# A change to a kernel

A Trainium2 kernel in raw Bass. Each change is traced through the code before it is run; then its result is given, and at the end why.

## The inputs

From the reference program:

~~~python
D_MODEL = 1024
BATCH = 1
SEQ = 1024
DEPTH = 1
DEC_BATCH = 1
DEC_SEQ = 64
PAST_LEN = 512
CHUNK = 64
D_MIX = D_MODEL
RW_WIDTH = D_MIX // 2
RW_HD = 64
RW_HEADS = RW_WIDTH // RW_HD
RW_W_RANK = 64
RW_A_RANK = 64
RW_G_RANK = 128
RW_COLS = 3 * RW_WIDTH + RW_W_RANK + RW_A_RANK + RW_G_RANK
RW_GN_EPS = 64e-5
DA_WIDTH = D_MIX - RW_WIDTH
DA_HEADS = 4
DA_HD = 64
DA_VD = 2 * DA_HD
DA_COLS = 3 * DA_WIDTH
DA_SCALE = 1.0 / math.sqrt(DA_HD)
ROT_DIM = DA_HD // 4
ROPE_THETA = 500000.0
Q_BLOCK = 128
IN_COLS = RW_COLS + DA_COLS
PEER_HEADS = 8
PEER_NKEYS = 128
PEER_N = PEER_NKEYS * PEER_NKEYS
PEER_DK = 256
PEER_HALF = PEER_DK // 2
PEER_TOPK = 16
PEER_BLOCK = 128
LN_EPS = 1e-5
ALPHA = (2.0 * DEPTH) ** 0.25
BETA = (8.0 * DEPTH) ** -0.25
kernel_name = 'hymba_rwkv7_diffattn_peer_stream_step'
~~~

The reference program's inputs, by name, type and shape:

~~~text
x_prompt: float32 [1, 1024, 1024]
x_sample: float32 [1, 64, 1024]
cache_k: float32 [1, 1, 512, 4, 128]
cache_v: float32 [1, 1, 512, 4, 128]
state_wkv: float32 [1, 1, 8, 64, 64]
state_shift: float32 [1, 1, 1, 1792]
ln_in_g: float32 [1024]
ln_in_b: float32 [1024]
w_in: float32 [1, 1024, 3328]
shift_mu: float32 [1, 1792]
rw_w0: float32 [1, 512]
rw_w2: float32 [1, 64, 512]
rw_a0: float32 [1, 512]
rw_a2: float32 [1, 64, 512]
rw_g2: float32 [1, 128, 512]
rw_kk: float32 [1, 512]
rw_ka: float32 [1, 512]
rw_rk: float32 [1, 8, 64]
rw_lnx_g: float32 [1, 512]
rw_lnx_b: float32 [1, 512]
da_lq1: float32 [1, 64]
da_lk1: float32 [1, 64]
da_lq2: float32 [1, 64]
da_lk2: float32 [1, 64]
da_subln_g: float32 [1, 128]
w_out: float32 [1, 1024, 1024]
ln1_g: float32 [1, 1024]
ln1_b: float32 [1, 1024]
peer_wq: float32 [1, 1024, 2048]
peer_subkeys: float32 [1, 8, 2, 128, 128]
peer_u: float32 [1, 16384, 1024]
peer_v: float32 [1, 16384, 1024]
ln2_g: float32 [1, 1024]
ln2_b: float32 [1, 1024]
~~~

## The kernel

This version passes the check below. Parts that the changes do not touch are left out, as marked.

~~~python
from contextlib import ExitStack
import math
import numpy as np
import concourse.bass as bass
from concourse import mybir
F32 = mybir.dt.float32
I32 = mybir.dt.int32
U32 = mybir.dt.uint32
ALU = mybir.AluOpType
ACT = mybir.ActivationFunctionType
AX = mybir.AxisListType
P = 128
D = 1024
KT = D // P
SEQ, DEC, PAST = 1024, 64, 512
CH = 64
HD = 64
RW = 512
NJ = RW // P
RW_COLS = 1792
DA = 512
ROT = 16
THETA = 500000.0
DA_SCALE = HD ** -0.5
LAM_INIT = 0.8 - 0.6 * math.exp(-0.3 * 0)
ALPHA = 2.0 ** 0.25
LN_EPS, GN_EPS = 1e-5, 64e-5
DECAY = -math.exp(-0.5)
PH, NK, TOPK = 8, 128, 16
SLOTS = PH * TOPK
SEG = 256
NCH = SEG // CH
NT = SEG // P
PIECE = 4
HALVES = 2
ROWS = HALVES * PIECE
BESIDE = 20
QUAD = 32
EIGHTH = 8
MU, W0, A0, KKW, KAW, RKW, LXG, LXB, SHIFT, SUBG = 0, 14, 18, 22, 26, 30, 34, 38, 42, 56
NPAR = 57
ROW_A, ROW_B = 4, 12
NCAND = ROW_A * TOPK + ROW_B * 4
NBLOCK = P + HD + 2 * P + 2 * CH + CH + 6 * CH + SEG + TOPK + QUAD + NPAR + 4 * HD
LOW = -3.0e38
class Segment:
    def __init__(self, n, sample, start, width):
        self.n, self.sample, self.start, self.width = n, sample, start, width
        self.rows = min(width, P)
        self.tiles = (width + P - 1) // P
        self.chunks = width // CH
        self.last = sample or start + width == SEQ
        self.past = PAST if sample else start
        self.first_tile = n * NT
        self.pos = (SEQ if sample else start)
SEGMENTS = [Segment(i, False, i * SEG, SEG) for i in range(SEQ // SEG)] + [Segment(SEQ // SEG, True, 0, DEC)]
TILES = [(s, t) for s in SEGMENTS for t in range(s.tiles)]
def main_steps(s):
    steps = [("embed", s, 0)]
    for j in range(NJ):
        steps += [("rwkv", s, j), ("levels", s, j), ("chunks", s, j)]
    steps += [("project", s, 0), ("query", s, 0)]
    steps += [("topk", s, t) for t in range(s.tiles)]
    return steps
def maps(s, t):
    return [(0, 1)] if s.past + t * P + s.rows <= 512 else [(0,), (1,)]
def stage(name, n, parts):
    out = [[((chain, x[0]), x[1], x[2]) for x in cuts(kind, s)] for chain, kind, s, j in parts]
    all_u, all_v = (sum(x[i] for y in out for x in y) for i in (1, 2))
    u, v = BUDGET[name]
    return [[(x[0], x[1] / all_u * u / n, x[2] / all_v * v / n) for x in y] for y in out]
def merged(s):
    out = stage("embed", 1, [("main", "embed", s, 0)])[0]
    for j in range(NJ):
        *r, a = stage("pair", 1, [("main", k, s, j) for k in ("rwkv", "levels", "chunks")] + [("attn", "attn", s, j)])
        r = [x for y in r for x in y]
        late = len(r) - 4
        places = [0, 1, 2, 3] + [3 + (late - 3) * (i + 1) // (len(a) - 4) for i in range(len(a) - 4)]
        for i, x in enumerate(r):
            out.append(x)
            out += [y for y, at in zip(a, places) if at == i]
    out += stage("project", 1, [("main", "project", s, 0)])[0] + stage("query", 1, [("main", "query", s, 0)])[0]
    return out + [x for t in range(s.tiles) for x in stage("topk", s.tiles, [("main", "topk", s, t)])[0]]
def folds(g):
    return P // TILES[g][0].rows
def u_slots(g):
    return SLOTS // folds(g)
def u_pieces(g):
    return u_slots(g) // PIECE
def u_before(g):
    return sum(u_pieces(x) for x in range(g))
def v_pieces(g):
    return TILES[g][0].rows // PIECE
def v_token(g, q, n):
    quads = TILES[g][0].rows // QUAD
    k = q * PIECE + n
    return k % quads, k // quads
def pieces_before(g):
    return sum(v_pieces(x) for x in range(g))
def fills(g):
    return QUAD // EIGHTH
def block_pieces(g):
    return v_pieces(g) // fills(g)
STEPS = {"main": [x for s in SEGMENTS for x in main_steps(s)], "attn": [("attn", s, j) for s in SEGMENTS for j in range(NJ)]}
BUDGET = {"embed": (0.065, 0.09), "pair": (0.67 / NJ, 0.54 / NJ), "project": (0.135, 0.055), "query": (0.085, 0.13), "topk": (0.045, 0.185)}
# ... lines 106 to 146 left out
def alternate(g):
    us = [("u", g, (q, part)) for q in range(u_pieces(g)) for part in range(2)] if g < len(TILES) else []
    vs = [("v", g - 1, (q, c)) for q in range(v_pieces(g - 1)) for c in range(2)]
    out, n = [], BESIDE if us else 0
    for i in range(n):
        out += us[i * len(us) // n:(i + 1) * len(us) // n] + vs[2 * i:2 * i + 2]
    return [("open", g, None)] + out + vs[2 * n:] + [("close", g, None)]
def ring_homes():
    wide_from = pieces_before(len(TILES) - 2) + BESIDE
    times = [0, 0, u_before(len(TILES)) // 2, u_before(len(TILES)) // 2]
    last, homes = [None] * 4, []
    for n in range(pieces_before(len(TILES))):
        half = n % 2 if n < wide_from else (n - wide_from) % 4
        times[half] += 1
        homes.append((half, times[half], last[half]))
        last[half] = n
    return homes
# ... lines 164 to 180 left out
    def __init__(self, eng, own):
        self.eng, self.own, self.seen, self.made = eng, own, {}, 0
    def next(self, sem, n=1):
        self.seen[sem.name] = self.seen.get(sem.name, 0) + n
        self.eng.wait_ge(sem, self.seen[sem.name])
    def rounds(self, sem, n=1):
        if self.seen.get(sem.name, 0):
            self.eng.wait_ge(sem, self.seen[sem.name])
        self.seen[sem.name] = self.seen.get(sem.name, 0) + n
    def link(self, ins):
        self.made += 1
        ins.then_inc(self.own, 1)
        self.eng.wait_ge(self.own, self.made)
    def told(self, ins, sem):
        ins.then_inc(sem, 1)
        self.next(sem)
def build(nc, ins, outs):
# ... lines 198 to 200 left out
    with ctx:
        def sb(name, shape, dt=F32):
            return ctx.enter_context(nc.sbuf_tensor(name, shape, dt))
        def sem(name):
            return ctx.enter_context(nc.semaphore(name))
        h_d = nc.dram_tensor("h_scratch", (SEG, D), F32, kind="Internal").ap()
        h1_d = nc.dram_tensor("h1_scratch", (len(TILES) * P, D), F32, kind="Internal").ap()
        kt_d = nc.dram_tensor("keys_scratch", (NJ, P, SEQ), F32, kind="Internal").ap()
        block_in = sb("block_in", [P, NBLOCK])
        at = [0]
        def part(*shape):
            n = int(np.prod(shape))
            a = block_in[:, at[0]:at[0] + n]
            at[0] += n
            if len(shape) == 2:
                a = a.rearrange("p (a b) -> p a b", b=shape[1])
            return a
# ... lines 218 to 227 left out
        par = part(NPAR)
# ... lines 229 to 238 left out
        lora_wa = sb("lora_wa", [P, RW])
        lora_g = sb("lora_g", [P, RW])
        rope = sb("rope", [P, len(TILES), ROT])
        ln2 = sb("ln2", [P, 2, D])
        hT = sb("hT", [P, KT, SEG])
        mixT = sb("mixT", [P, KT, SEG])
        wts = sb("wts", [P, 2, KT, 3 * P])
        wl_al = sb("wl_al", [P, SEG])
        gate_in = sb("gate_in", [P, SEG])
# ... lines 248 to 263 left out
        ARENA = 12880
        arena = sb("arena", [P, ARENA])
        top = [0]
        def carve(*shape):
            n = int(np.prod(shape))
            a = arena[:, top[0]:top[0] + n]
            top[0] += n
            assert top[0] <= ARENA, top[0]
            if len(shape) == 1:
                return a
            names = "abcd"[:len(shape)]
            kw = {c: v for c, v in zip(names[1:], shape[1:])}
            return a.rearrange(f"p ({' '.join(names)}) -> p {' '.join(names)}", **kw)
        top[0] = 3000
        ln_mix = carve(2, D)
        top[0] = 0
        st1 = carve(2, 6)
        mv1 = carve(2)
        sd1 = carve(1)
        raw2 = carve(2, SEG + 1)
        dif = carve(SEG)
        assert top[0] <= 3000
        top[0] = 3000 + 2 * D
        x_in = carve(NT, D)
        top[0] = 0
        raw = carve(3, SEG + 1)
        delta = carve(SEG)
        lw = carve(SEG)
        cum = carve(SEG)
        cumx = carve(SEG)
        a_t = carve(SEG)
        dec_x = carve(SEG)
        dec_n = carve(SEG)
        kk = carve(SEG)
        early_end = top[0]
        top[0] = 0
        joins = carve(5, NCH, CH)
        xm = carve(NCH, CH)
        zs = carve(NCH, CH)
        tok = carve(3, NCH, CH)
        yraw = carve(SEG)
        assert top[0] <= early_end
        top[0] = early_end
        rkv = carve(3, SEG)
        g_t = carve(SEG)
        dec_i = carve(SEG)
        sq = carve(SEG)
# ... lines 311 to 341 left out
        top[0] = 0
# ... lines 343 to 347 left out
        top[0] = 3000
# ... lines 349 to 359 left out
        top[0] = 0
        cand = carve(2, NCAND)
        hot = carve(SLOTS, TOPK)
        top[0] = 8900
# ... lines 364 to 367 left out
        top[0] = 9600
        lam_work = carve(HD)
        pm = ctx.enter_context(nc.psum_tensor("pm", [P, 6, 512], F32))
        pacc = ctx.enter_context(nc.psum_tensor("pacc", [P, 2, 512], F32))
# ... lines 372 to 382 left out
        S = {n: sem(n) for n in names}
# ... lines 384 to 386 left out
        PER_SEG_MAIN = 2 + NJ
        def enter(eng, me, kind, s, j):
            place = {"embed": 0, "rwkv": 1 + j, "attn": 1, "project": 1 + NJ}[kind]
            attn = NJ * s.n + {"embed": 0, "rwkv": 0, "attn": j, "project": NJ}[kind]
            for other in ("sp", "act", "pe", "dve"):
                if other != me:
                    eng.wait_ge(S["bar_" + other], PER_SEG_MAIN * s.n + place + 1)
                    if attn:
                        eng.wait_ge(S["abar_" + other], attn)
        def leave(eng, me, chain="main"):
            eng.drain().then_inc(S[("abar_" if chain == "attn" else "bar_") + me], 1)
        def landed(q):
            return 16 * (q // HALVES + 1)
        homes = ring_homes()
        def v_row(half, k):
            row = half % HALVES * PIECE + k
            return (ring_v[:, row, :], s_v[row]) if half < HALVES else (ring_u[:, row, :], s_u[row])
        def interleave(mixing, u_part, v_part, extra):
            for kind, g, arg in order:
                if kind == "mix":
                    assert next(mixing[arg[0]]) == arg[1]
                elif kind == "u":
                    u_part(g, *arg)
                elif kind == "v":
                    v_part(g, *arg)
                else:
                    extra(kind, g)
            assert all(next(x, None) is None for x in mixing.values())
        def score_map(s, t, c):
            nk = s.past + t * P + s.rows
            if len(maps(s, t)) == 1:
                return pm[0:s.rows, 3 + c, 0:nk]
            return pm[0:s.rows, 3:5, :].rearrange("p a n -> p (a n)")[:, 0:nk]
        def sl(s, t):
            return slice(t * P, t * P + s.rows)
        def cols(s, c):
            return slice(c * CH, c * CH + CH)
        def halves():
            return (slice(0, HD), slice(HD, P))
        def x_rows(s, t):
            src = ins["x_sample"] if s.sample else ins["x_prompt"]
            return src[0, s.start + t * P:s.start + t * P + s.rows, :]
        def column(k, x):
            return wts[:, k % 2, :, x * P:(x + 1) * P]
        def queries(j):
            return range(3 * j, min(3 * j + 3, 2 * PH))
        def set_width(kind, j):
            if kind == "embed":
                return 2 * P
            return P * len(queries(j)) if kind == "q" else 2 * P if (kind, j) == ("out", 2) else 3 * P
        SETS = []
        for s in SEGMENTS:
            SETS.append(("embed", 0))
            for j in range(NJ):
                SETS += [("rwkv", j), ("attn", j)]
            SETS += [("out", i) for i in range(3)] + [("q", i) for i in range(6)]
        PER_SEG = 2 * NJ + 1 + 9
        def set_number(kind, s, j):
            base = s.n * PER_SEG
            return base + {"embed": 0, "rwkv": 1 + 2 * j, "attn": 2 + 2 * j, "out": 2 * NJ + 1 + j,
                           "q": 2 * NJ + 4 + j}[kind]
        def weights_in(k):
            return 16 * (k // 2 + 1)
        @block.sync
        def _(sp):
            tl = Tally(sp, None)
            loaded = [0]
            def load_set(k):
                if k < len(SETS):
                    n = set_width(*SETS[k])
                    src = ins["sets"][k % PER_SEG, :, 0:KT * n].rearrange("p (k n) -> p k n", n=n)
                    sp.dma_start(wts[:, k % 2, :, 0:n], src).then_inc(S[f"w{k % 2}"], 16)
# ... lines 459 to 466 left out
            for kind, s, j in sp_steps:
                out_k, out_v = (k_s, v_s) if s.sample else (k_p, v_p)
                if kind == "embed":
# ... lines 470 to 477 left out
                    if s.n == 0:
                        load_set(0)
                        load_set(1)
                        sp.dma_start(lora_wa[0:64, :], ins["rw_w2"][0]).then_inc(S["late_in"], 16)
                        sp.dma_start(lora_wa[64:128, :], ins["rw_a2"][0]).then_inc(S["late_in"], 16)
                        sp.dma_start(lora_g[:, :], ins["rw_g2"][0]).then_inc(S["late_in"], 16)
                        sp.dma_start(rope[:, :, :], ins["rope"].rearrange("p (t c) -> p t c", c=ROT)).then_inc(S["late_in"], 16)
                        sp.dma_start(state[:, 1, :, :], ins["state"].rearrange("p (j v) -> p j v", j=NJ)).then_inc(S["late_in"], 16)
                        for i, name in enumerate(("ln2_g", "ln2_b")):
                            sp.dma_start(ln2[:, i, :], ins[name][0].partition_broadcast(P)).then_inc(S["late_in"], 16)
                    for t in range(s.tiles):
                        tl.next(S["h_ready"])
# ... lines 490 to 507 left out
                elif kind == "attn":
# ... lines 509 to 524 left out
                    if not s.sample:
                        sp.dma_start(kt_d[j, :, s.past:s.past + s.width], keysT[:, s.past:s.past + s.width]).then_inc(S["kt_stored"], 16)
                        tl.next(S["kt_stored"], 16)
                    sp.sem_inc(S["abar_sp"], 1)
# ... lines 529 to 566 left out
            def gather(table, out, index, landing):
                pool.indirect_dma_start(out=out, out_offset=None, in_=table,
                                        in_offset=bass.IndirectOffsetOnAxis(ap=index.bitcast(U32), axis=0)).then_inc(landing, 16)
            def u_piece(g, q):
                seg, t = TILES[g]
                n = u_before(g) + q
                if n >= HALVES:
                    pool.wait_ge(S["u_used"], n - HALVES + 1)
                for k in range(PIECE):
                    row, slot = n % HALVES * PIECE + k, q * PIECE + k
                    gather(ins["peer_u"][0], ring_u[:, row, :], idx[:, seg.n % 2, t, slot:slot + 1], s_u[row])
# ... lines 578 to 591 left out
            def store(g):
                seg, t = TILES[g]
                pool.wait_ge(S["y_ready"], g + 1)
                r = slice(seg.start + t * P, seg.start + t * P + seg.rows)
                pool.dma_start((y_s if seg.sample else y_p)[0, r, :], h1[0:seg.rows, g % 3, :]).then_inc(S["y_stored"], 16)
# ... lines 597 to 615 left out
        def _(act):
# ... lines 617 to 623 left out
            def u_part(g, q, part):
                pass
            def spread_block(g, b):
                n, quads = sum(fills(x) for x in range(g)) + b, TILES[g][0].rows // QUAD
                if n >= 2:
                    act.wait_ge(S["v_summed"], pieces_before(g) + (b - 1) * block_pieces(g if b > 0 else g - 1))
                    gone = n - 2 - sum(fills(x) for x in range(g - 1)) if b < 2 else b - 2
                    old = TILES[g - 1][0].rows // QUAD if b < 2 else quads
                    tl.link(act.activation(diagonal(n % 2, old, gone), zeros[:, 0:old * EIGHTH].rearrange("p (a b) -> p a b", b=EIGHTH), ACT.Copy))
                src = wgt_t[:, 0:quads * QUAD].rearrange("p (a b) -> p a b", b=QUAD)[:, :, b * EIGHTH:(b + 1) * EIGHTH]
                act.activation(diagonal(n % 2, quads, b), src, ACT.Copy).then_inc(S["spread_ready"], 1)
            def diagonal(half, quads, b):
                block = spread_w[:, half, 0:quads, :, :].rearrange("p a t m -> p a (t m)")
                return block[:, :, b * EIGHTH:b * EIGHTH + (EIGHTH - 1) * (QUAD + 1) + 1:QUAD + 1]
            def v_part(g, q, c):
                k, left = divmod(q, block_pieces(g))
                if c == 0 and left == 0 and 1 <= k < fills(g) - 1:
                    spread_block(g, k + 1)
            def extra(kind, g):
# ... lines 643 to 648 left out
                elif kind == "close":
# ... lines 650 to 652 left out
                    if g > 0:
                        rows = TILES[g - 1][0].rows
                        tl.next(S["mv2s"])
                        act.activation(sd2[0:rows, :], mv2[0:rows, 1:2], ACT.Sqrt, bias=eps_ln[0:rows, :]).then_inc(S["sd2s"], 1)
            def mixing(steps):
                for kind, s, j in steps:
                    if kind == "embed":
                        enter(act, "act", kind, s, j)
                        for t in range(s.tiles):
                            tl.next(S["mv"])
                            act.activation(sd1[0:s.rows], mv1[0:s.rows, 1:2], ACT.Sqrt, bias=eps_ln[0:s.rows, :]).then_inc(S["sd"], 1)
                            for i in range(2):
                                tl.next(S["t_full"])
                                act.activation(hT[:, 4 * i:4 * i + 4, sl(s, t)],
                                               pm[:, i, :].rearrange("p (k n) -> p k n", n=P)[:, :, 0:s.rows],
                                               ACT.Copy).then_inc(S["t_read"], 1)
                            yield "tile"
                        for x in range(2):
                            tl.next(S["lora_full"])
                            act.activation(raw2[:, x, 1:1 + s.width], pm[:, 2 + x, 0:s.width], ACT.Copy).then_inc(S["lora_read"], 1)
                        yield "lora"
                        tl.next(S["lora_mixed"])
                        act.activation(wl_al[0:64, 0:s.width], wl_al[0:64, 0:s.width], ACT.Tanh)
                        act.activation(gate_in[:, 0:s.width], gate_in[:, 0:s.width], ACT.Sigmoid)
                        leave(act, "act")
                        yield "end"
                    elif kind == "rwkv":
                        enter(act, "act", kind, s, j)
                        w = s.width
                        for x in (1, 0, 2):
                            tl.next(S["raw_full"])
                            act.activation(raw[:, x, 1:1 + w], pm[:, x, 0:w], ACT.Copy).then_inc(S["raw_read"], 1)
                        tl.next(S["lo_full"])
                        act.activation(lw[:, 0:w], pm[:, 1, 0:w], ACT.Sigmoid, bias=par[:, W0 + j:W0 + j + 1]).then_inc(S["lo_sig"], 1)
                        tl.next(S["lo_full"])
                        act.activation(a_t[:, 0:w], pm[:, 0, 0:w], ACT.Sigmoid, bias=par[:, A0 + j:A0 + j + 1]).then_inc(S["lo_sig"], 1)
                        tl.next(S["lo_full"])
                        act.activation(g_t[:, 0:w], pm[:, 2, 0:w], ACT.Copy).then_inc(S["lo_sig"], 1)
                        yield "raw"
                        yield "shifted"
                        tl.next(S["cum_ready"])
                        act.activation(dec_i[:, 0:w], cum[:, 0:w], ACT.Exp)
                        act.activation(dec_n[:, 0:w], cum[:, 0:w], ACT.Exp, scale=-1.0)
                        act.activation(dec_x[:, 0:w], cumx[:, 0:w], ACT.Exp).then_inc(S["exps"], 1)
                        tl.next(S["n2_full"])
                        act.activation(nrm[:, 0:w], pm[:, 0, 0:w], ACT.Sqrt).then_inc(S["nrm_ready"], 1)
                        yield "decay"
                        yield "grams"
                        tl.next(S["tok_full"])
                        act.activation(tok[:, 0:2, 0:s.chunks, :],
# ... lines 703 to 707 left out
                    elif kind == "levels":
                        for l in range(1, 6):
                            tl.next(S["z_full"])
                            act.activation(zs[:, 0:s.chunks, :], pm[:, 1, 0:s.width].rearrange("p (c n) -> p c n", n=CH),
                                           ACT.Copy).then_inc(S["z_read"], 1)
                            if l < 5:
                                tl.next(S["xm_full"])
                                act.activation(xm[:, 0:s.chunks, :], pm[:, 2, 0:s.width].rearrange("p (c n) -> p c n", n=CH),
                                               ACT.Copy).then_inc(S["x_ready"], 1)
                            tl.next(S["xz_full"])
                            act.activation(xt[:, 0:s.chunks, :], pm[:, 0, 0:s.width].rearrange("p (c n) -> p c n", n=CH),
                                           ACT.Copy).then_inc(S["xt_ready"], 1)
                            yield "level"
                    elif kind == "chunks":
# ... lines 722 to 737 left out
                        tl.next(S["var_full"])
                        act.activation(nrm[:, 0:w], pm[:, 1, 0:w], ACT.Sqrt, bias=eps_gn[:, :]).then_inc(S["ysd"], 1)
                        if s.last:
                            tl.next(S["out_full"])
                            act.activation(s_out, pm[:, 0, 0:HD], ACT.Copy).then_inc(S["out_read"], 1)
                        leave(act, "act")
                        yield "variance"
                        yield "end"
                    elif kind == "attn":
# ... lines 747 to 753 left out
                        for t in range(s.tiles):
                            tl.next(S["qkT_full"])
                            bank = 5 - 2 * t
                            act.activation(qT[:, sl(s, t)], pm[:, bank, 0:s.rows], ACT.Copy).then_inc(S["qkT_read"], 1)
                            act.activation(keysT[:, s.past + t * P:s.past + t * P + s.rows], pm[:, bank, P:P + s.rows],
                                           ACT.Copy).then_inc(S["qkT_read"], 1)
                        yield "rope"
                        for t in range(s.tiles):
# ... lines 762 to 785 left out
                            tl.link(act.activation(o_sq[0:r], o_s[0:r], ACT.Square, accum_out=ss[0:r]))
                            act.activation(rms[0:r], ss[0:r], ACT.Sqrt, bias=eps_ln[0:r, :], scale=1.0 / P).then_inc(S["rms_ready"], 1)
                            yield "probs"
                            tl.next(S["oT_full"])
                            act.activation(mixT[:, NJ + j, sl(s, t)], pm[:, 4, P:P + r], ACT.Copy, scale=sub_scale[:, :]).then_inc(S["oT_read"], 1)
                            yield "out"
                        leave(act, "act", "attn")
                        yield "end"
                    elif kind == "project":
# ... lines 795 to 797 left out
                        for t in range(s.tiles):
                            tl.next(S["mv"])
                            act.activation(sd3[0:s.rows], mv3[0:s.rows, 1:2], ACT.Sqrt, bias=eps_ln[0:s.rows, :]).then_inc(S["sd"], 1)
                            for i in range(2):
                                tl.next(S["t_full"])
# ... lines 803 to 806 left out
                    elif kind == "query":
                        for c in range(2 * PH):
                            tl.next(S["q_full"])
                            if c >= 2:
                                act.wait_ge(S["qs_full"], s.n * 2 * PH + c - 1)
                            act.activation(qsT[:, c % 2, 0:s.width], pm[:, c % 2, 0:s.width], ACT.Copy).then_inc(S["q_read"], 1)
                            if c % 4 == 3:
                                act.wait_ge(S["qs_full"], s.n * 2 * PH + c + 1)
# ... lines 815 to 844 left out
        def _(pe):
# ... lines 846 to 848 left out
            pe.sem_inc(S["bar_pe"], 1)
            def dense(out, lhs, rhs):
                for k in range(KT):
                    x = pe.matmul(out, lhs(k), rhs(k), start=(k == 0), stop=(k == KT - 1))
                return x
            def transpose_tile(s, t, src, bank):
                for i in range(2):
                    if t > 0:
                        tl.next(S["t_read"])
                    for k in range(4):
                        x = pe.transpose(pm[:, bank + i, k * P:k * P + s.rows], src[0:s.rows, t, (4 * i + k) * P:(4 * i + k + 1) * P],
                                         ident[0:s.rows, 0:s.rows])
                    x.then_inc(S["t_full"], 1)
            def per_head(bank, col, width, lhs, rhs, start=True, stop=True):
                for h in halves():
                    x = pe.matmul(pm[h, bank, col:col + width], lhs[h], rhs[h], start=start, stop=stop, skip_group_check=True)
                return x
            def keep_block(bank, w, old):
                for h in halves():
                    pe.matmul(pm[h, bank, 0:w], ident[h, h], old[h].rearrange("p c n -> p (c n)")[:, 0:w], start=True, stop=False,
                              skip_group_check=True)
            def u_part(g, q, part):
                pass
            def v_part(g, q, c):
                n = pieces_before(g) + q
                b, left = divmod(q, block_pieces(g))
                blocks = sum(fills(x) for x in range(g)) + b
                if c == 0 and left == 0:
                    pe.wait_ge(S["spread_ready"], blocks + 1)
                half, times, before = homes[n]
# ... lines 879 to 890 left out
            def extra(kind, g):
                if kind == "open" and g > 0:
                    rows = TILES[g - 1][0].rows
                    if g > 1:
                        pe.wait_ge(S["f_read"], g - 1)
                    pe.wait_ge(S["weight_ready"], g)
                    if folds(g - 1) == 1:
                        x = pe.transpose(pacc[:, 0, 0:rows], wgt[0:rows, :], ident[0:rows, 0:rows])
                    else:
                        for h in halves():
                            x = pe.matmul(pacc[h, 0, 0:rows], wgt[h, 0:u_slots(g - 1)], ident[h, h], start=True, stop=True, skip_group_check=True)
                    x.then_inc(S["weight_turned"], 1)
            def mixing(steps):
                for kind, s, j in steps:
                    if kind == "embed":
                        enter(pe, "pe", kind, s, j)
                        k0 = set_number("embed", s, 0)
                        for t in range(s.tiles):
                            tl.next(S["h_ready"])
                            transpose_tile(s, t, x_in, 0)
                            yield "tile"
                        tl.next(S["t_read"], 2)
                        pe.wait_ge(S[f"w{k0 % 2}"], weights_in(k0))
                        for x in range(2):
                            dense(pm[:, 2 + x, 0:s.width], lambda k: column(k0, x)[:, k, :], lambda k: hT[:, k, 0:s.width]
                                  ).then_inc(S["lora_full"], 1)
                        leave(pe, "pe")
                        yield "lora"
                        yield "end"
                    elif kind == "rwkv":
                        enter(pe, "pe", kind, s, j)
                        w = s.width
                        k0 = set_number("rwkv", s, j)
                        if s.n == 0 and j == 0:
                            pe.wait_ge(S["late_in"], 16 * 7)
                        pe.wait_ge(S[f"w{k0 % 2}"], weights_in(k0))
                        for x in (1, 0, 2):
                            dense(pm[:, x, 0:w], lambda k: column(k0, x)[:, k, :], lambda k: hT[:, k, 0:w]).then_inc(S["raw_full"], 1)
                        c = slice(j * P, (j + 1) * P)
                        for bank, m, x in ((1, lora_wa[0:64, c], wl_al[0:64, 0:w]), (0, lora_wa[64:128, c], wl_al[64:128, 0:w]),
                                           (2, lora_g[:, c], gate_in[:, 0:w])):
                            tl.next(S["raw_read"])
                            pe.matmul(pm[:, bank, 0:w], m, x, start=True, stop=True).then_inc(S["lo_full"], 1)
                        yield "raw"
                        tl.next(S["sq_ready"])
                        tl.next(S["lo_sig"], 3)
                        pe.matmul(pm[:, 0, 0:w], ones2[:, :], sq[:, 0:w], start=True, stop=True).then_inc(S["n2_full"], 1)
                        yield "shifted"
                        yield "decay"
                        tl.next(S["kr_ready"])
                        tl.next(S["nrm_ready"])
                        for c in range(s.chunks):
                            x = per_head(1, c * P, P, bt[:, cols(s, c)], kr[:, c].rearrange("p a t -> p (a t)"))
# ... lines 944 to 986 left out
                    elif kind == "chunks":
# ... lines 988 to 1005 left out
                            x = per_head(0, SEG + c * CH, CH, us, lt_ab[:, c, 1, :], False, True)
                            if c == s.chunks - 1:
                                x.then_inc(S["y_full"], 1)
                            yield "state"
                        tl.next(S["st_new"])
                        w = s.width
                        tl.next(S["y_read"])
                        pe.matmul(pm[:, 2, 0:w], mean2[:, :], yraw[:, 0:w], start=True, stop=True).then_inc(S["mean_full"], 1)
                        if s.last:
                            for h in halves():
                                x = pe.matmul(pm[h, 0, 0:HD], st[h], ident[h, h], start=True, stop=True)
                            x.then_inc(S["out_full"], 1)
                        yield "mean"
                        tl.next(S["ysq_ready"])
                        pe.matmul(pm[:, 1, 0:w], mean2[:, :], sq[:, 0:w], start=True, stop=True).then_inc(S["var_full"], 1)
                        leave(pe, "pe")
                        yield "variance"
                        yield "end"
                    elif kind == "attn":
                        enter(pe, "pe", kind, s, j)
                        k0 = set_number("attn", s, j)
                        pe.wait_ge(S[f"w{k0 % 2}"], weights_in(k0))
                        for t in range(s.tiles):
                            dense(pm[0:s.rows, 3 + t, 0:3 * P], lambda k: hT[:, k, sl(s, t)],
                                  lambda k: wts[:, k0 % 2, k, :]).then_inc(S["qkv_full"], 1)
                        yield "qkv"
                        for t in range(s.tiles):
                            tl.next(S["roped"])
                            for n in range(2):
                                x = pe.transpose(pm[:, 5 - 2 * t, n * P:n * P + s.rows], qk[0:s.rows, t, n * P:(n + 1) * P],
# ... lines 1036 to 1041 left out
                        for t in range(s.tiles):
# ... lines 1043 to 1045 left out
                            for which in maps(s, t):
                                if which == (1,):
                                    tl.next(S["half_ready"])
                                for c in which:
                                    hc = halves()[c]
                                    for n in range(0, nk, 512):
                                        m = min(512, nk - n)
                                        bank = 3 + (c if len(which) > 1 else n // 512)
                                        x = pe.matmul(pm[0:r, bank, 0:m], qT[hc, sl(s, t)], keysT[hc, n:n + m], start=True, stop=True)
                                x.then_inc(S["sc_full"], 1)
# ... lines 1056 to 1076 left out
                    elif kind == "project":
                        enter(pe, "pe", kind, s, j)
                        for i in range(3):
                            k0 = set_number("out", s, i)
                            pe.wait_ge(S[f"w{k0 % 2}"], weights_in(k0))
                            for n in range(3 * i, min(3 * i + 3, KT)):
                                for t in range(s.tiles):
# ... lines 1084 to 1093 left out
                    elif kind == "query":
                        def query(c):
                            k0 = set_number("q", s, c // 3)
                            if c % 3 == 0:
                                pe.wait_ge(S[f"w{k0 % 2}"], weights_in(k0))
                            dense(pm[:, c % 2, 0:s.width], lambda k: column(k0, c % 3)[:, k, :], lambda k: hT[:, k, 0:s.width]
                                  ).then_inc(S["q_full"], 1)
# ... lines 1101 to 1139 left out
        def _(v):
# ... lines 1141 to 1155 left out
            def layer_norm(x, stats, mv, sd, r, gain, said, dev, ready):
                for i in range(2):
                    tl.link(v.bn_stats(stats[0:r, i, :], x[:, i * 512:(i + 1) * 512]))
                tl.told(v.bn_aggr(mv[0:r], stats[0:r].rearrange("p a b -> p (a b)")), said)
                tl.next(dev)
                tl.link(v.reciprocal(sd[0:r], sd[0:r]))
                tl.link(v.tensor_scalar(x, x, mv[0:r, 0:1], sd[0:r], ALU.subtract, ALU.mult))
                tl.link(v.tensor_tensor(x, x, gain[0:r, 0, :], ALU.mult))
                tl.told(v.tensor_tensor(x, x, gain[0:r, 1, :], ALU.add), ready)
            def shift(dst, src, w, mu, kept, tmp):
                tl.link(v.tensor_copy(src[:, 0:1], kept))
                tl.link(v.tensor_tensor(tmp[:, 0:w], src[:, 0:w], src[:, 1:w + 1], ALU.subtract))
                tl.link(v.scalar_tensor_tensor(dst, tmp[:, 0:w], mu, src[:, 1:w + 1], ALU.mult, ALU.add))
                tl.link(v.tensor_copy(kept, src[:, w:w + 1]))
            def u_part(g, q, part):
                n = u_before(g) + q
                for k in range(part * PIECE // 2, (part + 1) * PIECE // 2):
                    row, slot = n % HALVES * PIECE + k, q * PIECE + k
                    v.wait_ge(s_u[row], landed(n))
                    x = v.tensor_tensor_reduce(ring_u[:, row, :], ring_u[:, row, :], h1[:, g % 3, :], 1.0, 0.0, ALU.mult, ALU.add,
                                               dots[:, slot:slot + 1])
                if part == 1:
                    x.then_inc(S["u_used"], 1)
            def v_part(g, q, c):
                pass
# ... lines 1181 to 1201 left out
            def mixing(steps):
                for kind, s, j in steps:
                    if kind == "embed":
# ... lines 1205 to 1211 left out
                        which = 1 if s.sample else 0
                        for x, dst in enumerate((wl_al, gate_in)):
                            tl.next(S["lora_read"])
                            shift(dst[:, 0:s.width], raw2[:, x, :], s.width, par[:, MU + 12 + x:MU + 13 + x], prev[:, which, 12 + x:13 + x], dif)
                        v.drain().then_inc(S["lora_mixed"], 1)
                        leave(v, "dve")
                        yield "end"
                    elif kind == "rwkv":
                        enter(v, "dve", kind, s, j)
                        w = s.width
                        which = 1 if s.sample else 0
                        R, K, V = (rkv[:, x, 0:w] for x in range(3))
                        if s.n == 0 and j == 0:
                            v.wait_ge(S["late_in"], 16 * 7)
                        def chunked(x):
                            return x.rearrange("p (c t) -> p c t", t=CH)
                        yield "raw"
                        for x in (1, 0, 2):
                            tl.next(S["raw_read"])
                            c = 4 * x + j
                            shift(rkv[:, x, 0:w], raw[:, x, :], w, par[:, MU + c:MU + c + 1], prev[:, which, c:c + 1], delta)
                            if x == 1:
                                tl.link(v.tensor_scalar(kk[:, 0:w], K, par[:, KKW + j:KKW + j + 1], None, ALU.mult))
                                tl.told(v.tensor_tensor(sq[:, 0:w], kk[:, 0:w], kk[:, 0:w], ALU.mult), S["sq_ready"])
                        yield "shifted"
                        tl.next(S["lo_sig"])
                        tl.link(v.tensor_scalar(lw[:, 0:w], lw[:, 0:w], DECAY, None, ALU.mult))
                        tl.link(v.tensor_tensor_scan(cum[:, 0:w], restart[:, 0:w], lw[:, 0:w], 0.0, ALU.mult, ALU.add))
                        tl.told(v.tensor_tensor(cumx[:, 0:w], cum[:, 0:w], lw[:, 0:w], ALU.subtract), S["cum_ready"])
                        tl.next(S["lo_sig"], 2)
                        tl.link(v.tensor_scalar(delta[:, 0:w], a_t[:, 0:w], par[:, KAW + j:KAW + j + 1], one_minus_ka[:, j:j + 1], ALU.mult, ALU.add))
                        tl.link(v.tensor_tensor(K, K, delta[:, 0:w], ALU.mult))
                        tl.link(v.scalar_tensor_tensor(rkk[:, 0:w], K, par[:, RKW + j:RKW + j + 1], R, ALU.mult, ALU.mult))
                        yield "decay"
                        tl.next(S["nrm_ready"])
                        tl.link(v.tensor_scalar(nrm[:, 0:w], nrm[:, 0:w], 1e-12, None, ALU.max))
                        tl.link(v.reciprocal(nrm[:, 0:w], nrm[:, 0:w]))
                        tl.link(v.tensor_tensor(kk[:, 0:w], kk[:, 0:w], nrm[:, 0:w], ALU.mult))
                        tl.link(v.scalar_tensor_tensor(sq[:, 0:w], kk[:, 0:w], -1.0, a_t[:, 0:w], ALU.mult, ALU.mult))
                        tl.next(S["exps"])
                        tl.link(v.tensor_tensor(kr[:, 0:s.chunks, 0, :], chunked(kk[:, 0:w]), chunked(dec_x[:, 0:w]), ALU.mult))
# ... lines 1253 to 1255 left out
                        n = s.chunks
                        def gram(bank, width):
                            return pm[:, bank, 0:n * width].rearrange("p (c t) -> p c t", t=width)
                        mask = causal[:, :, :].rearrange("p a t -> p (a t)")[:, None, :].to_broadcast([P, n, P])
                        yield "grams"
# ... lines 1261 to 1388 left out
                        def flat(x):
                            return x[0:r].rearrange("p h k -> p (h k)")
# ... lines 1391 to 1417 left out
def top16(v, tl, x, work, values, places):
    tl.link(v.max(values[:, 0:8], x))
    tl.link(v.max_index(places[:, 0:8], values[:, 0:8], x))
    tl.link(v.match_replace(work, values[:, 0:8], x, LOW))
    tl.link(v.max(values[:, 8:16], work))
    tl.link(v.max_index(places[:, 8:16], values[:, 8:16], work))
_INS = ['x_prompt', 'x_sample', 'ln_in_g', 'ln_in_b', 'rw_w2', 'rw_a2', 'rw_g2', 'ln1_g', 'ln1_b', 'peer_u', 'peer_v',
        'ln2_g', 'ln2_b']
_OUTS = [(1, 1024, 1024), (1, 64, 1024), (1, 1, 1024, 4, 128), (1, 1, 1024, 4, 128), (1, 1, 8, 64, 64),
         (1, 1, 1, 1792), (1, 1, 64, 4, 128), (1, 1, 64, 4, 128), (1, 1, 8, 64, 64), (1, 1, 1, 1792)]
def rope_tables():
    half = ROT // 2
    pos = np.concatenate([np.arange(SEQ), PAST + np.arange(DEC)]).astype(np.float32)
    inv = np.power(np.float32(THETA), -np.arange(half, dtype=np.float32) * np.float32(2.0 / ROT)).astype(np.float32)
    ang = pos[:, None] * inv[None, :]
    both = np.concatenate([np.cos(ang), np.sin(ang)], 1).astype(np.float32)
    out = np.zeros((len(TILES) * P, ROT), np.float32)
    out[0:SEQ + DEC] = both
    return np.ascontiguousarray(out.reshape(len(TILES), P, ROT).transpose(1, 0, 2).reshape(P, -1))
def weight_sets(inputs):
    w_in, w_out, w_q = (np.asarray(inputs[n])[0] for n in ("w_in", "w_out", "peer_wq"))
    sets = [w_in[:, 3 * RW:3 * RW + 2 * P]]
    for j in range(NJ):
        sets.append(np.concatenate([w_in[:, x * RW + j * P:x * RW + (j + 1) * P] for x in range(3)], 1))
        sets.append(np.concatenate([w_in[:, RW_COLS + x * DA + j * P:RW_COLS + x * DA + (j + 1) * P] for x in range(3)], 1))
    sets += [w_out[:, 3 * P * i:3 * P * (i + 1)] for i in range(3)]
    sets += [w_q[:, 3 * P * i:3 * P * (i + 1)] for i in range(6)]
    out = np.zeros((len(sets), P, KT * 3 * P), np.float32)
    for i, w in enumerate(sets):
        out[i, :, 0:KT * w.shape[1]] = w.reshape(KT, P, -1).transpose(1, 0, 2).reshape(P, -1)
    return out
def constants():
    p = np.arange(P)[:, None]
    t = np.arange(CH)[None, :]
    r = p % CH
    same = (p // HD == np.arange(P)[None, :] // HD).astype(np.float32)
    causal = [(t > r), (t >= r)]
    first = (t // 2 * 2 + 1 == r) & (t % 2 == 0)
    lower = [(r // (2 * w) == t // (2 * w)) & (r % (2 * w) < w) & (t % (2 * w) >= w) for w in (1 << l for l in range(6))]
    restart = np.ones((P, SEG)) * (np.arange(SEG) % CH != 0)
    parts = [np.eye(P), r == t, same, same / HD] + causal + [first] + lower
    parts += [restart, np.ones((P, 1)) * np.arange(TOPK), np.zeros((P, QUAD))]
    return [np.asarray(x, np.float32) for x in parts]
def parameters(inputs):
    names = ("shift_mu", "rw_w0", "rw_a0", "rw_kk", "rw_ka", "rw_rk", "rw_lnx_g", "rw_lnx_b", "state_shift", "da_subln_g")
    cols = [np.asarray(inputs[n]).reshape(-1, P).T for n in names]
    return cols + [np.broadcast_to(np.asarray(inputs[n]).reshape(1, HD), (P, HD)) for n in ("da_lq1", "da_lk1", "da_lq2", "da_lk2")]
def kernel(**inputs):
# ... lines 1466 to 1469 left out
    for name in _INS:
        arrays[f"in_{name}"] = np.ascontiguousarray(inputs[name])
        ins[name] = nc.dram_tensor(f"in_{name}", arrays[f"in_{name}"].shape, F32, kind="ExternalInput").ap()
# ... lines 1473 to 1478 left out
    for name, x in laid.items():
        arrays[f"in_{name}"] = np.ascontiguousarray(x, dtype=np.float32)
        ins[name] = nc.dram_tensor(f"in_{name}", arrays[f"in_{name}"].shape, F32, kind="ExternalInput").ap()
    outs = [nc.dram_tensor(f"out_{i}", shape, F32, kind="ExternalOutput").ap() for i, shape in enumerate(_OUTS)]
# ... lines 1483 to 1486 left out
~~~

## The check

Each version is built for the chip and then run in the instruction-level simulator with its race detector on. The run must end, and the outputs must be finite and agree with the reference within bounds. A version can fail by a data race, a semaphore race, a deadlock, NaN or inf, wrong values, a read of memory that it has not written, or a refusal by the build. The simulator fills memory that was never written with NaN and refuses most reads of bytes that still belong to an earlier tile. The race detector takes semaphore waits and drains, with what follows from them, as order. Queue order serves between TensorE's matmuls and transposes, except in the row-tile case below; on another engine it does not order a compute instruction's write after an earlier compute instruction's read, whatever the distance. It also counts as data races, when nothing orders them, two engines on one PSUM bank and 32-partition quadrant, reads included; two matmuls from different row tiles of one tiling mode into one bank and quadrant; and two Pool instructions in which different Q7 cores both read or both write the same 16 partitions, the cores being counted from each operand's start partition. A wait on an engine's compute instruction covers its earlier compute instructions. Most reads of SBUF or PSUM bytes last written under another tensor's name are refused, padding included.

## Change 1, to the kernel above

~~~diff
--- before.py
+++ after.py
@@ -280,9 +280,10 @@
         st1 = carve(2, 6)
         mv1 = carve(2)
         sd1 = carve(1)
+        top[0] = 4200
         raw2 = carve(2, SEG + 1)
         dif = carve(SEG)
-        assert top[0] <= 3000
+        assert top[0] <= 3000 + 2 * D
         top[0] = 3000 + 2 * D
         x_in = carve(NT, D)
         top[0] = 0
@@ -426,6 +427,7 @@
         def x_rows(s, t):
             src = ins["x_sample"] if s.sample else ins["x_prompt"]
             return src[0, s.start + t * P:s.start + t * P + s.rows, :]
+        RAW = ((1, 0), (2, 2), (0, 1))
         def column(k, x):
             return wts[:, k % 2, :, x * P:(x + 1) * P]
         def queries(j):
@@ -677,17 +679,17 @@
                         leave(act, "act")
                         yield "end"
                     elif kind == "rwkv":
+                        w = s.width
+                        for x, bank in RAW:
+                            tl.next(S["raw_full"])
+                            act.activation(raw[:, x, 1:1 + w], pm[:, bank, 0:w], ACT.Copy).then_inc(S["raw_read"], 1)
                         enter(act, "act", kind, s, j)
-                        w = s.width
-                        for x in (1, 0, 2):
-                            tl.next(S["raw_full"])
-                            act.activation(raw[:, x, 1:1 + w], pm[:, x, 0:w], ACT.Copy).then_inc(S["raw_read"], 1)
                         tl.next(S["lo_full"])
-                        act.activation(lw[:, 0:w], pm[:, 1, 0:w], ACT.Sigmoid, bias=par[:, W0 + j:W0 + j + 1]).then_inc(S["lo_sig"], 1)
+                        act.activation(lw[:, 0:w], pm[:, 0, 0:w], ACT.Sigmoid, bias=par[:, W0 + j:W0 + j + 1]).then_inc(S["lo_sig"], 1)
                         tl.next(S["lo_full"])
-                        act.activation(a_t[:, 0:w], pm[:, 0, 0:w], ACT.Sigmoid, bias=par[:, A0 + j:A0 + j + 1]).then_inc(S["lo_sig"], 1)
+                        act.activation(a_t[:, 0:w], pm[:, 2, 0:w], ACT.Sigmoid, bias=par[:, A0 + j:A0 + j + 1]).then_inc(S["lo_sig"], 1)
                         tl.next(S["lo_full"])
-                        act.activation(g_t[:, 0:w], pm[:, 2, 0:w], ACT.Copy).then_inc(S["lo_sig"], 1)
+                        act.activation(g_t[:, 0:w], pm[:, 1, 0:w], ACT.Copy).then_inc(S["lo_sig"], 1)
                         yield "raw"
                         yield "shifted"
                         tl.next(S["cum_ready"])
@@ -900,6 +902,10 @@
                         for h in halves():
                             x = pe.matmul(pacc[h, 0, 0:rows], wgt[h, 0:u_slots(g - 1)], ident[h, h], start=True, stop=True, skip_group_check=True)
                     x.then_inc(S["weight_turned"], 1)
+            def raw_row(s, j, x, bank):
+                k = set_number("rwkv", s, j)
+                pe.wait_ge(S[f"w{k % 2}"], weights_in(k))
+                dense(pm[:, bank, 0:s.width], lambda n: column(k, x)[:, n, :], lambda n: hT[:, n, 0:s.width]).then_inc(S["raw_full"], 1)
             def mixing(steps):
                 for kind, s, j in steps:
                     if kind == "embed":
@@ -918,17 +924,17 @@
                         yield "lora"
                         yield "end"
                     elif kind == "rwkv":
+                        w = s.width
+                        if j == 0:
+                            if s.n == 0:
+                                pe.wait_ge(S["late_in"], 16 * 7)
+                            tl.next(S["lora_read"], 2)
+                            for x, bank in RAW:
+                                raw_row(s, j, x, bank)
                         enter(pe, "pe", kind, s, j)
-                        w = s.width
-                        k0 = set_number("rwkv", s, j)
-                        if s.n == 0 and j == 0:
-                            pe.wait_ge(S["late_in"], 16 * 7)
-                        pe.wait_ge(S[f"w{k0 % 2}"], weights_in(k0))
-                        for x in (1, 0, 2):
-                            dense(pm[:, x, 0:w], lambda k: column(k0, x)[:, k, :], lambda k: hT[:, k, 0:w]).then_inc(S["raw_full"], 1)
                         c = slice(j * P, (j + 1) * P)
-                        for bank, m, x in ((1, lora_wa[0:64, c], wl_al[0:64, 0:w]), (0, lora_wa[64:128, c], wl_al[64:128, 0:w]),
-                                           (2, lora_g[:, c], gate_in[:, 0:w])):
+                        for bank, m, x in ((0, lora_wa[0:64, c], wl_al[0:64, 0:w]), (2, lora_wa[64:128, c], wl_al[64:128, 0:w]),
+                                           (1, lora_g[:, c], gate_in[:, 0:w])):
                             tl.next(S["raw_read"])
                             pe.matmul(pm[:, bank, 0:w], m, x, start=True, stop=True).then_inc(S["lo_full"], 1)
                         yield "raw"
@@ -1015,11 +1021,22 @@
                             for h in halves():
                                 x = pe.matmul(pm[h, 0, 0:HD], st[h], ident[h, h], start=True, stop=True)
                             x.then_inc(S["out_full"], 1)
+                        elif j + 1 < NJ:
+                            raw_row(s, j + 1, *RAW[0])
                         yield "mean"
                         tl.next(S["ysq_ready"])
                         pe.matmul(pm[:, 1, 0:w], mean2[:, :], sq[:, 0:w], start=True, stop=True).then_inc(S["var_full"], 1)
                         leave(pe, "pe")
+                        if not s.last and j + 1 < NJ:
+                            raw_row(s, j + 1, *RAW[1])
                         yield "variance"
+                        if j + 1 < NJ:
+                            if s.last:
+                                tl.next(S["out_read"])
+                                raw_row(s, j + 1, *RAW[0])
+                                raw_row(s, j + 1, *RAW[1])
+                            tl.next(S["ysd"])
+                            raw_row(s, j + 1, *RAW[2])
                         yield "end"
                     elif kind == "attn":
                         enter(pe, "pe", kind, s, j)
@@ -1226,7 +1243,7 @@
                         def chunked(x):
                             return x.rearrange("p (c t) -> p c t", t=CH)
                         yield "raw"
-                        for x in (1, 0, 2):
+                        for x, bank in RAW:
                             tl.next(S["raw_read"])
                             c = 4 * x + j
                             shift(rkv[:, x, 0:w], raw[:, x, :], w, par[:, MU + c:MU + c + 1], prev[:, which, c:c + 1], delta)
~~~

### Trace

1. Hunks in order.
 - Arena: `raw2` and `dif` move from column 15 to column 4200; the assert moves to 3000 + 2*D.
 - `RAW = ((1, 0), (2, 2), (0, 1))` pairs a row x with a PSUM bank.
 - ScalarE `rwkv`: the three copies into `raw` now run before `enter`; the lo banks become 0, 2, 1.
 - TensorE: new `raw_row` (waits weights, writes a bank, increments `raw_full`). For j == 0 it runs after `lora_read`, before `enter`. For later j it runs inside `chunks` of j-1: RAW[0] beside the mean, RAW[1] after `leave`, RAW[2] after a new wait on `ysd`; in last segments RAW[0] waits on `out_read`.
 - VectorE: `shift` loops over `RAW`, in the same x order but (1, 2, 0).

2. Arena sums. `raw2` takes 2*257 = 514 columns, 4200 to 4714; `dif` ends at 4970. `ln_mix` covers 3000 to 5048 and `x_in` starts at 5048, so the assert holds. Is `ln_mix` still being read when ScalarE writes `raw2`? That write follows `lora_full`, which follows the transposes of every tile, which follow `h_ready`, the last result of each layer norm. The gain reads are over. `ln_mix` already lies under `rkv` (2819 onward), so it cannot have survived from segment to segment before either; its load is in left-out lines. No fault is shown here.

3. ScalarE writes `raw` (columns 0 to 771) before `enter`. At j == 0 what lies there is `st1`, `mv1` and `sd1` in columns 0 to 15. Their last VectorE use is before `h_ready`, which TensorE waits for before the matmuls that lead to `raw_full`. The old `raw2` would have been under these writes too, and the move takes it away. Closed.

4. At j+1 the bytes under `raw` are `joins[0]` to `joins[3]` in part (0 to 1280). TensorE's reads of them in `levels` come earlier on its queue than the raw matmul, and `raw_full` covers earlier TensorE instructions. `yraw` is at 2560 to 2816, outside `raw`. VectorE's chunk code is left out, so its own late use of `joins` cannot be settled.

5. Banks at j == 0. The embed step leaves banks 2 and 3 with the lora product, which ScalarE reads, incrementing `lora_read` twice a segment. TensorE's `tl.next(S["lora_read"], 2)` asks 2, 4, 6, 8, 10, equal to the increments. Banks 0 and 1 were drained by `tl.next(S["t_read"], 2)`. Closed by those two lines.

6. The lo matmuls: RAW order reads banks 0, 2, 1, and the lo matmuls write banks 0, 2, 1, each after one `raw_read`. ScalarE then reads 0 as `lw`, 2 as `a_t`, 1 as `g_t`, matching `lora_wa[0:64]`, `lora_wa[64:128]`, `lora_g`. VectorE takes K, V, R in the order that ScalarE writes x = 1, 2, 0. All consistent. `n2` then writes bank 0 after `tl.next(S["lo_sig"], 3)`.

7. RAW[0] on bank 0 in `chunks`: it follows `st_new` and `y_read`, so y in bank 0 has been read. RAW[1] on bank 2 follows `ysq_ready`, which comes after the mean is used. Other accesses there are partly in left-out lines.

8. RAW[2] on bank 1. TensorE writes the variance: `pe.matmul(pm[:, 1, 0:w], mean2[:, :], sq[:, 0:w], ...).then_inc(S["var_full"], 1)`. ScalarE reads it with `act.activation(nrm[:, 0:w], pm[:, 1, 0:w], ACT.Sqrt, ...).then_inc(S["ysd"], 1)`. Does `tl.next(S["ysd"])` hold RAW[2] until that read? The increment is made for every j, four a segment. The wait sits under `if j + 1 < NJ:`, so TensorE's tally advances three a segment.
 - Segment 0: j = 0, 1, 2 wait for 1, 2, 3; the reads give 1, 2, 3. Correct. At j = 3 ScalarE makes it 4 and TensorE counts nothing.
 - Segment 1, j = 0: the read will make 5; TensorE waits for 3 + 1 = 4, already met by segment 0.
 - Segment 3, j = 0: the read makes 13; the wait is for 10.
 - Segment 4, j = 2: the read makes 19; the wait is for 15.
 Printed TensorE code has no other use of `ysd`.

9. Does anything else order it? Between the variance matmul and RAW[2] TensorE has its `leave` drain (its own work only), RAW[1], and a weights wait met before. `merged` puts the last attention part at `late = len(r) - 4`, before "mean", so no attention wait on ScalarE falls between "variance" and "end". Peer parts may fall there: they wait on gathers, and only at the start of a block on `spread_ready`. `enter` for j+1 comes after RAW[2]. So in segment 1, j = 0, the dense matmul into bank 1 and the Sqrt reading bank 1 are unordered. The Trainium skill's PSUM page says that a TensorE write and a ScalarE read of one bank and quadrant at once is a collision, and RAW[2] begins a new accumulation over the variance.

10. `out_read` has the same shape: increments at all four j of a last segment, waits at three. Segment 3 waits 1, 2, 3 and the fourth is uncounted; segment 4, j = 0 waits for 4 while its read makes 5, so bank 0 can be rewritten while `s_out` is copied. This comes later than step 9.

11. Deadlock check: RAW[0] of j+1 needs weight set 3 + 2j, which shares slot 1 with set 1 + 2j. That set's last use is `raw_full` of j, long before. The load lines are left out; the printed lines show no cycle. `ysd` and `out_read` are only ever incremented by ScalarE, so no wait has two possible sources.

12. Weighing: the `ysd` count falls behind by one per segment, and in segment 1, j = 0, TensorE's RAW[2] on bank 1 is unordered with ScalarE's variance read. Wrong values may follow from the same fault, but the race detector should name the bank conflict first. The `out_read` lag ranks second. Forecast: a data race.

Verdict before the run: it fails with a data race (chance of passing: 4 in 100).

### Result

The version failed with a data race.

~~~text
PsumBankConflict: PSUM bank conflict (core 0): PE WRITE(pm) and the earlier Activation READ(pm) both use PSUM bank 1, partitions 0-31, and nothing orders them: the earlier instruction is Activation instruction #366 and engine PE is only synchronized with Activation instructions through #365.
Prior Instruction I-8780 : ACT Activation wait:S[var_full]>=5 out=[dt.float32@arena_set+4355:[[12880, 128], [1, 256]]] in=[dt.float32@pm_set+512:[[3072, 128], [1, 256]], dt.float32@eps_gn_set:[[1, 128], [1, 1]], 1, 0] func=ActivationFunctionType.Sqrt  update:S[ysd]++1
Current Instruction I-13649 :  PE Matmult wait:S[w1]>=176 out=[dt.float32@pm_set+512:[[3072, 128], [1, 256]]] in=[dt.float32@hT_set:[[2048, 128], [1, 256]], dt.float32@wts_set+3072:[[6144, 128], [1, 128]]] start_tensor_calc=True stop_tensor_calc=False tile_size=(128, 128) tile_position=(0, 0) 
~~~

## Trying a fix

Step 8 found this fault: `var_full>=5` and `ysd` mark ScalarE's Sqrt of segment 1, j = 0, on bank 1; `w1>=176` marks RAW[2] for j = 1. The tally needs all four `ysd` steps; step 10's `out_read` lag needs the same cure.

~~~diff
--- before.py
+++ after.py
@@ -1031,10 +1031,11 @@
                             raw_row(s, j + 1, *RAW[1])
                         yield "variance"
+                        if s.last:
+                            tl.next(S["out_read"])
+                        tl.next(S["ysd"])
                         if j + 1 < NJ:
                             if s.last:
-                                tl.next(S["out_read"])
                                 raw_row(s, j + 1, *RAW[0])
                                 raw_row(s, j + 1, *RAW[1])
-                            tl.next(S["ysd"])
                             raw_row(s, j + 1, *RAW[2])
                         yield "end"
~~~

TensorE now counts four `ysd` a segment and four `out_read` in each last segment, so segment 1, j = 0 waits for 5 and segment 4, j = 0 waits for 5 on `out_read`. The added waits at j = 3 follow `var_full` and `out_full`, already issued, so no cycle appears. The remaining risk is the last segments, which the failed run had not reached: `s_out` is placed and stored in left-out lines, and `raw` is now written before `enter`. A pass is likely. Chance of passing: 80 in 100.

The patched version passed the check.

The patch cures the fault: TensorE now counts every `ysd` and `out_read` increment, and the order was accepted through the last segments. It keeps the early raw products and gives up only that TensorE also waits at j = 3, with no RAW write to follow. The forecast's worry over `s_out` rested on left-out lines; the run reported no fault there. The `out_read` lag was not tested alone, and the patched version was not run on a chip.

## Why change 1 failed

The deciding rule is that a TensorE write and a ScalarE read of one bank and quadrant need an order between them, as the check and the Trainium skill's PSUM page both say. The old kernel wrote bank 1 for the next j only after `enter`, which waits for ScalarE's `bar_` increment, made after the Sqrt. A chip that overlapped the two would raise `PSUM_COLLISION` and could read wrong data (not run).

The trace in hindsight. The trace's forecast was right, and for the reported cause. Steps 8 and 9 decided it, and both hold: the count falls behind, and no other order stands in for it.

Step 1 calls VectorE's new x order the same and then gives (1, 2, 0); the replaced loop was `for x in (1, 0, 2):`, so the order did change, as step 6 uses it. Step 2's 2819 recounts: `raw` takes 771 columns and eight tiles of 256 follow.

Step 10's lag in `out_read` is not in the message, which reports the earlier conflict; the patched version counts it too. Steps 2, 4 and 7 rested partly on left-out lines, and the passing run reports no fault there.

To carry over. When a wait that keeps a running count is added under a condition, check that the count still takes in every increment made up to the one it is meant for, also those made where the condition is false; an increment left uncounted lets a later wait be met by an older one.
